# A change to a kernel

A Trainium2 kernel in raw Bass. Each change is traced through the code before it is run; then its result is given, and at the end why.

## The inputs

From the reference program:

~~~python
D_MODEL = 1024
BATCH = 1
SEQ = 128
DEPTH = 2
DEC_BATCH = 1
DEC_SEQ = 1024
PAST_LEN = 128
GRID_W = 64
N_BRANCH = 3
NA_HEADS = 8
NA_HEAD_DIM = 64
NA_WIDTH = NA_HEADS * NA_HEAD_DIM
NA_WIN_ROWS = 8
NA_WIN_COLS = 16
FNET_GROUPS = 4
FNET_GROUP_DIM = 128
FNET_WIDTH = FNET_GROUPS * FNET_GROUP_DIM
DIFF_HEADS = 4
DIFF_QK_DIM = 64
DIFF_V_DIM = 2 * DIFF_QK_DIM
DIFF_WIDTH = DIFF_HEADS * DIFF_V_DIM
BRANCH_WIDTH = 512
IN_WIDTH = 4 * NA_WIDTH + 2 * FNET_WIDTH + 4 * DIFF_WIDTH + N_BRANCH * D_MODEL
ROPE_BASE = 10000.0
EPS = 1e-6
Q_BLOCK = 128
NEG_INF = -1e30
kernel_name = "hybrid_diffusion_na_fnet_diffattn_step"
F32 = jnp.float32
_drawn_inputs = setup_inputs
def setup_inputs(seed: int = 0) -> dict:
    key = jax.random.key(seed)
    ks = jax.random.split(key, 24)
    n = jax.random.normal
    D = D_MODEL
    return {
        "x_prompt": n(ks[0], (BATCH, SEQ, D), F32),
        "x_sample": n(ks[1], (DEC_BATCH, DEC_SEQ, D), F32),
        "cache_na_k": n(ks[2], (DEC_BATCH, DEPTH, NA_HEADS, PAST_LEN, NA_HEAD_DIM), F32),
        "cache_na_v": n(ks[3], (DEC_BATCH, DEPTH, NA_HEADS, PAST_LEN, NA_HEAD_DIM), F32),
        "cache_diff_k": n(ks[4], (DEC_BATCH, DEPTH, DIFF_HEADS, PAST_LEN, 2 * DIFF_QK_DIM), F32),
        "cache_diff_v": n(ks[5], (DEC_BATCH, DEPTH, DIFF_HEADS, PAST_LEN, DIFF_V_DIM), F32),
        "c": n(ks[6], (DEC_BATCH, D), F32),
        "c_ctx": n(ks[7], (D,), F32),
        "norm_g": 1.0 + 0.02 * n(ks[8], (DEPTH, D), F32),
        "w_mod": 0.5 * D ** -0.5 * n(ks[9], (DEPTH, D, 3 * D), F32),
        "b_mod": 0.01 * n(ks[10], (DEPTH, 3 * D), F32),
        "w_in": D ** -0.5 * n(ks[11], (DEPTH, D, IN_WIDTH), F32),
        "na_rpb": 0.1 * n(ks[12], (DEPTH, NA_HEADS, 2 * NA_WIN_ROWS - 1, 2 * NA_WIN_COLS - 1), F32),
        "fnet_w": FNET_WIDTH ** -0.5 * n(ks[13], (DEPTH, FNET_WIDTH, FNET_WIDTH), F32),
        "diff_lq1": 0.1 * n(ks[14], (DEPTH, DIFF_QK_DIM), F32),
        "diff_lk1": 0.1 * n(ks[15], (DEPTH, DIFF_QK_DIM), F32),
        "diff_lq2": 0.1 * n(ks[16], (DEPTH, DIFF_QK_DIM), F32),
        "diff_lk2": 0.1 * n(ks[17], (DEPTH, DIFF_QK_DIM), F32),
        "diff_subln_g": 1.0 + 0.02 * n(ks[18], (DEPTH, DIFF_V_DIM), F32),
        "w_branch": BRANCH_WIDTH ** -0.5 * n(ks[19], (DEPTH, N_BRANCH, BRANCH_WIDTH, D), F32),
        "w_out": D ** -0.5 * n(ks[20], (DEPTH, D, D), F32),
        "final_g": 1.0 + 0.02 * n(ks[21], (D,), F32),
    }
def setup_inputs(seed=0):
    import zlib
    import numpy as np
    out = dict(_drawn_inputs(seed))
    spreads = {}
    factors = {'cache_na_k': 6.031,
     'cache_na_v': 5.075,
     'cache_diff_k': 4.796,
     'cache_diff_v': 4.496,
     'norm_g': 2.93,
     'b_mod': 4.14,
     'na_rpb': 39.32,
     'diff_lq1': 4.379,
     'diff_lk1': 5.297,
     'diff_lq2': 4.386,
     'diff_lk2': 6.101,
     'diff_subln_g': 8.0,
     'final_g': 7.519}
    for name, (base, spread) in spreads.items():
        noise = np.random.default_rng([zlib.crc32(name.encode()), seed]).standard_normal(out[name].shape)
        drawn = base * np.exp(spread * noise) if base else spread * noise
        out[name] = jnp.asarray(drawn.astype(out[name].dtype))
    for name, factor in factors.items():
        out[name] = (out[name] * factor).astype(out[name].dtype)
    return out
~~~

## The kernel

This version passes the check below. Parts that the changes do not touch are left out, as marked.

~~~python
import math
from collections import namedtuple
import numpy as np
import concourse.bass as bass
from concourse import mybir
F32 = mybir.dt.float32
F32R = mybir.dt.float32r
ALU = mybir.AluOpType
ACT = mybir.ActivationFunctionType
AX = mybir.AxisListType
P = 128
DEPTH = 2
D = 1024
KT = D // P
TL = 1024
TC = 128
T = TL + TC
TILES = T // P
LT = TL // P
CH = 384
NC = T // CH
PAST = 128
GW = 64
FIN_GROUPS = ((0, 2), (2, 6), (6, TILES))
WIN = 8
HEADS = 4
BW = 512
BK = BW // P
EPS = 1e-6
MODS = 3 * KT
# ... lines 31 to 40 stand in the diff
    at = {"na": (0, 2, 4, 6), "df": (11, 14, 16, 18)}[ph][p]
    out = []
    for kind in kinds:
        if kind == "g":
            out.append(("g", l, "", at))
            at += 1
        else:
            out.append((kind, l, ph, p + 1))
    return out
def plan():
    out = []
    for l in range(DEPTH):
        for ph in ("na", "fn", "df"):
            if ph == "fn":
                out += [(r, l, ph, m) for r in "uzw" for m in range(HEADS)]
                continue
            out += [(r, l, ph, 0) for r in "qkv"]
            for p in range(HEADS):
                out += [("z", l, ph, p)] + fillers(l, ph, p)
        out += [("b", l, "", i) for i in range(3 * KT)]
        out += [("o", l, "", m) for m in range(KT)]
    return out
def in_units(c):
    return c[0] in "qkvg" or (c[0] == "z" and c[2] != "fn")
STREAM = plan()
CHUNK = {c: i for i, c in enumerate(STREAM)}
SPLIT = STREAM
SPLIT_NO = {c: i for i, c in enumerate(SPLIT)}
JOBS = [c for c in SPLIT if not in_units(c) and c[0] != "o"]
JOB_NO = {c: i for i, c in enumerate(JOBS)}
# ... lines 71 to 73 left out
JOB_BEFORE = {c: next((x for x in JOBS[i - 1::-1] if bank_group(x) == bank_group(c)), None) if i else None
              for i, c in enumerate(JOBS)}
UNIT_JOBS = [c for c in SPLIT if in_units(c)]
UNIT_NO = {c: i for i, c in enumerate(UNIT_JOBS)}
PLAIN_NO = {c: i for i, c in enumerate(c for c in UNIT_JOBS if c[0] != "z")}
ZGATE_NO = {c: i for i, c in enumerate(c for c in UNIT_JOBS if c[0] == "z")}
def gate_no(c):
    return c[1] * 3 * KT + c[3]
def na_steps(l, p):
    units = [(c, n) for c in fillers(l, "na", p) for n in range(NC)]
    more, steps = len(units) - TILES, []
    for t in range(TILES):
        steps.append([units.pop(0) for _ in range(2 if t < more else 1)])
# ... lines 87 to 89 left out
def df_steps(l, h):
# ... lines 91 to 93 left out
    for t in range(TILES):
        steps.append([units.pop(0) for _ in range(2 if t in two else 1)])
    return steps
def df_banks(h, y, x):
    units, turned, out = [y, x, y, x], [], []
    for t, of in enumerate(df_steps(0, h)[1:]):
        two, pv = len(of) > 1, t % 2 or t == LT
        units += [x, y][:len(of)]
        turned.append(y)
        out.append(x if two else y)
# ... lines 104 to 112 left out
def unit_banks():
    banks, before = {}, {}
    for l in range(DEPTH):
        for ph in ("na", "df"):
            order = [((r, l, ph, 0), n, 3 * i + n if i < 2 else (6, 7, 0)[n]) for i, r in enumerate("qkv") for n in range(NC)]
            for p in range(HEADS):
                z = ("z", l, ph, p)
                if ph == "na":
                    order += [(z, n, 2 + n % 2) for n in range(NC)]
                    order += [(c, n, 2 + (i + 1) % 2) for i, (c, n) in enumerate(sum(na_steps(l, p), []))]
# ... lines 123 to 148 left out
def build(nc, x_in, cache_na_k, cache_na_v, cache_diff_k, cache_diff_v, cvec, norm_g, w_mod,
          b_mod, w_in, rpb, fnet_w, lams, subln_g, w_branch, w_out, final_g, rope, dft_c, dft_x, dft_t,
          y_out, new_na_k, new_na_v, new_diff_k, new_diff_v, xs_dram, outs_dram, gates_dram):
    base = (nc.sbuf_base + 31) // 32 * 32
    TB = T * 4
    TILE_B = P * 4
# ... lines 155 to 162 left out
    keep = Place(base)
    hhi = keep("hhi", [P, KT, T], F32R)
    hlo = keep("hlo", [P, KT, T], F32R)
    wraw = keep("wraw", [P, 2, KT, P])
    whi = keep("whi", [P, 2, KT, P], F32R)
    wlo = keep("wlo", [P, 2, KT, P], F32R)
    ident = keep("ident", [P, P])
    ones = keep("ones", [P, P])
    eps = keep("eps", [P, 1])
    gcol = keep("gcol", [P, DEPTH, KT])
    fgcol = keep("fgcol", [P, KT])
    bcol = keep("bcol", [P, DEPTH, MODS])
    subg = keep("subg", [P, DEPTH])
    modr = keep("modr", [P, MODS, 2])
    mul_a = keep("mul_a", [P, KT, 2])
    mul_g = keep("mul_g", [P, KT, 2])
    neglam = keep("neglam", [P, DEPTH])
    lprod = keep("lprod", [P, DEPTH, 2])
    lexp = keep("lexp", [P, DEPTH, 2])
    cth = keep("cth", [P, KT, 2])
    craw = keep("craw", [P, KT, 2])
    y0 = keep.at
    arena0 = y0 + KT * TB
    TK = T + PAST
    pl = Place(arena0)
    xT = pl("xT", [P, KT, T])
    ysum = nc.alloc_sbuf_tensor_at("ysum", [P, KT, T], F32, offset=arena0)
    sq = pl("sq", [P, 2, T])
    rstd = pl("rstd", [P, T])
    tn = pl("tn", [P, 2, T])
# ... lines 193 to 199 stand in the diff
    kraw = pl("kraw", [P, TK])
    vT = pl("vT", [P, T])
    high_at = pl.at
    qh = pl("qh", [P, T], F32R)
    ql = pl("ql", [P, T], F32R)
    kh = pl("kh", [P, TK], F32R)
    kl = pl("kl", [P, TK], F32R)
    vhi = pl("vhi", [P, TILES + 1, P], F32R)
    vlo = pl("vlo", [P, TILES + 1, P], F32R)
    vraw = pl("vraw", [P, P])
    gst_at = pl.at
    gst = pl("gst", [P, T])
    zs_at = pl.at
    zs = pl("zs", [P, T])
    obuf = pl("obuf", [P, T])
    stat = pl("stat", [P, 2, 8])
    na_at = pl.at
    gst2 = pl("gst2", [P, T])
    bias_free = pl.at
    bias = pl("bias", [P, 2, 2, BIAS_W])
    mraw = pl("mraw", [P, KT, P])
    sn = pl("sn", [P, 2, 4 * P])
    pth = pl("pth", [P, 2, 4, 2, P], F32R)
    ptl = pl("ptl", [P, 2, 4, 2, P], F32R)
    csilp = pl("csilp", [P, KT, 32])
    mrow4 = pl("mrow4", [P, P])
    fold4 = pl("fold4", [P, 2])
# ... lines 227 to 248 left out
    tab_t.append(pl("tab_t3", [P, 4, HK + 2]))
    tab_x = pl("tab_x", [P, 2, P])
    uT = pl("uT", [P, 2, T])
    fout = nc.alloc_sbuf_tensor_at("fout", [P, 2, T], F32, offset=pl.at - 2 * TB)
    f_tiles = [high_at + k * TB for k in range(6)] + [pl.at, pl.at + TB]
    low = Place(high_at + 6 * TB)
# ... lines 255 to 257 left out
    pl.at += 2 * TB
    ft = pl("ft", [P, T])
    xcs.append(pl("xcs1", [P, 2, P]))
# ... lines 261 to 269 left out
    def branch_tiles(name, first):
        return [nc.alloc_sbuf_tensor_at(f"{name}{k}", [P, T], F32R, offset=a) for k, a in enumerate(first)]
    fhi, flo = branch_tiles("fhi", f_tiles[:HEADS]), branch_tiles("flo", f_tiles[HEADS:])
    omh = [branch_tiles("omh0", (high_at, high_at + 2 * TB, base, base + TB)),
           branch_tiles("omh1", [base + (4 + k) * TB for k in range(BK)]),
           branch_tiles("omh2", [y0 + k * TB for k in range(BK)])]
    oml = [branch_tiles("oml0", (high_at + TB, high_at + 3 * TB, base + 2 * TB, base + 3 * TB)),
           branch_tiles("oml1", [base + (8 + k) * TB for k in range(BK)]),
           branch_tiles("oml2", [y0 + (BK + k) * TB for k in range(BK)])]
    pl = Place(arena0 + KT * TB)
# ... lines 280 to 287 left out
    res_at = [y0 + i * 2 * KT * TILE_B for i in range(4)] + [arena0 + KT * TB + i * 2 * KT * TILE_B for i in range(2)]
    wres_hi = [nc.alloc_sbuf_tensor_at(f"wres_hi{i}", [P, KT, P], F32R, offset=a) for i, a in enumerate(res_at)]
    wres_lo = [nc.alloc_sbuf_tensor_at(f"wres_lo{i}", [P, KT, P], F32R, offset=a + KT * TILE_B) for i, a in enumerate(res_at)]
# ... lines 291 to 295 left out
    early = [nc.alloc_sbuf_tensor_at(f"early{k}", [P, T], F32, offset=a)
             for k, a in enumerate((raw_at, raw_at + TB, raw_at + 2 * TB, zs_at))]
    def branch_raw(i):
        return early[i][:] if i < BK else oraw[:, i % 2, :]
    lamraw = nc.alloc_sbuf_tensor_at("lamraw", [P, DEPTH, 4, 64], F32, offset=y0 + 2 * KT * MOD_GROUP * TILE_B)
    lammul = nc.alloc_sbuf_tensor_at("lammul", [P, DEPTH, 2, 64], F32, offset=y0 + 2 * KT * MOD_GROUP * TILE_B + DEPTH * 4 * 64 * 4)
    ps = nc.alloc_psum_tensor("ps", [P, 8, 512], F32)
# ... lines 303 to 307 left out
    names = """setup_load m_load0 m_load1 m_load2 m_load3 x_in0 x_in1 x_in2 x_in3 mrow_done mrow_copied mod_folded mod_added ones_ready setup_done sq_paired sq_summed w_load0 w_load1 w_hi w_lo w_used
# ... lines 309 to 315 left out
    S = namedtuple("Semaphores", names)(*[nc.alloc_semaphore(n) for n in names])
    w_load, o_load, x_load = (S.w_load0, S.w_load1), (S.o_load0, S.o_load1), (S.x_load0, S.x_load1, S.x_load2, S.x_load3)
    m_load = (S.m_load0, S.m_load1, S.m_load2, S.m_load3)
# ... lines 319 to 359 left out
    with nc.Block() as block:
        @block.sync
        def _(sp):
# ... lines 363 to 387 left out
                if kind == "g":
                    sp.wait_ge(*unit_evac(c, NC - 1))
                    src = na_gates[p % 2] if p < GATES_NA else gst
                    sp.dma_start(gates_dram[p], src[:]).then_inc(S.g_store, 16)
                if kind in "kv":
                    out = {"na": (new_na_k, new_na_v), "df": (new_diff_k, new_diff_v)}[ph]["kv".index(kind)]
                    src = kraw[:, TL + PAST:] if kind == "k" else vT[:, TL:]
                    sp.wait_ge(*unit_evac(c, NC - 1))
                    sp.dma_start(out[l, p], src).then_inc(S.k_store, 16)
            def mod_to(n_end):
                while mods[0] < n_end:
                    i = mods[0]
                    if i:
                        sp.wait_ge(S.mr_used, i)
                    sp.dma_start(mraw[:], w_mod[late_mod(i)]).then_inc(S.mr_load, 16)
                    mods[0] += 1
            def cached(l, ph, p, n):
                ck, cv = {"na": (cache_na_k, cache_na_v), "df": (cache_diff_k, cache_diff_v)}[ph]
                if p:
                    sp.wait_ge(S.x_split, 2 * n)
                sp.dma_start(kraw[:, TL:TL + PAST], ck[l, p]).then_inc(S.kc_load, 16)
                if p:
                    sp.wait_ge(S.vc_lo, n)
                sp.dma_start(vraw[:], cv[l, p]).then_inc(S.vc_load, 16)
            for out, src in ((craw[:], cvec), (gcol[:], norm_g), (bcol[:], b_mod), (subg[:], subln_g), (fgcol[:], final_g)):
                sp.dma_start(out, src).then_inc(S.setup_load, 16)
            sp.dma_start(lamraw[:], lams.rearrange("(o a) b c -> o a b c", o=1).broadcast_to([P, DEPTH, 4, 64])
# ... lines 415 to 423 stand in the diff
                weights_to(CHUNK["q", l, "na", 0] + 3)
                if l:
                    sp.wait_ge(S.store, 16 * NC)
                sp.wait_ge(S.h_ready, KT + l * NC * KT)
                cached(l, "na", 0, 2 * HEADS * l)
                sp.dma_start(bias[:, 0], rpb[l, 0]).then_inc(S.bias_load, 16)
                for r in "qkv":
                    keep_streaming((r, l, "na", 0))
                for p in range(HEADS):
                    n, u = 2 * HEADS * l + p, l * HEADS + p
                    weights_to(CHUNK["z", l, "na", p] + 3)
                    if p + 1 < HEADS:
                        cached(l, "na", p + 1, n + 1)
                        if p:
                            sp.wait_ge(S.na_b, u * 2 * TILES)
                        sp.dma_start(bias[:, (p + 1) % 2], rpb[l, p + 1]).then_inc(S.bias_load, 16)
                    for j, c in enumerate(fillers(l, "na", p)):
                        weights_to(CHUNK[c] + 3)
                        if l + 1 < DEPTH:
                            mod_to(MOD_STEPS * p + (3, 4, 6, 7, 8)[j])
                        keep_streaming(c)
                        if p == HEADS - 1 and j == 0:
                            sp.wait_ge(S.x_split, 2 * (n + 1))
                            sp.wait_ge(S.v_done, 3 * (n + 1))
                            sp.wait_ge(S.vc_lo, n + 1)
                            sp.wait_ge(S.k_store, 32 * (n + 1))
                            sp.wait_ge(S.na_b, u * 2 * TILES)
# ... lines 451 to 498 left out
                def result(n, half):
                    ms = slice(half * KT // 2, (half + 1) * KT // 2)
# ... lines 501 to 549 left out
        def _(pe):
            mm = nc.tensor.matmul
            def job(c, mhi, mlo, rows_ready=None, between={}):
                s, at, kt = SPLIT_NO[c], 3 * bank_group(c), chunk_k(c)
                mhi, mlo = ([of[k] if c[0] in "bw" else of[:, k, :] for k in range(kt)] for of in (mhi, mlo))
# ... lines 555 to 568 left out
            def unit(c, n, k0=0, k1=KT):
                s, bank = SPLIT_NO[c], BANK[c, n]
                if k0 == 0:
# ... lines 572 to 575 left out
                for k in range(k0, k1):
# ... lines 577 to 579 left out
                if k1 == KT:
                    x.then_inc(unit_done(c, n)[0], 1)
            def first_units(l, k0=0, k1=KT):
                cs = [("q", l, "na", 0), ("k", l, "na", 0)]
                if k0 == 0:
                    for c in cs:
                        pe.wait_ge(S.w_lo, SPLIT_NO[c] + 1)
                for k, c in [(k, c) for k in range(k0, min(k1, QK_TOGETHER)) for c in cs] + [
                        (k, c) for c in cs for k in range(max(k0, QK_TOGETHER), k1)]:
                    pe.wait_ge(S.h_ready, KT * l + k + 1)
                    for s in (SPLIT_NO[c],):
                        for a, b in ((whi, hhi), (whi, hlo), (wlo, hhi)):
                            for n in range(NC):
                                x = mm(ps[:, BANK[c, n], 0:CH], a[:, s % 2, k, :], b[:, k, n * CH:(n + 1) * CH],
                                       start=(k == 0 and a is whi and b is hhi), stop=(k == KT - 1 and a is wlo))
                                if k == KT - 1 and a is wlo:
                                    x.then_inc(unit_done(c, n)[0], 1)
            def transposed(bank, srcs):
                for j, src in enumerate(srcs):
                    x = nc.tensor.transpose(ps[:, bank, j * P:(j + 1) * P], src, ident[:])
                return x
            def values_to_rows(n, v, i, bank):
                pe.wait_ge(*unit_evac(v, (1, 2, 2)[i]))
                transposed(bank, [vT[:, t * P:(t + 1) * P] for t in range(4 * i, min(4 * i + 4, TILES))]
                           ).then_inc(S.v_done, 1)
            def score(outs, t, k0, k1):
                for i, (a, b) in enumerate(((qh, kh), (qh, kl), (ql, kh))):
                    for e, out in outs:
                        r = slice(64 * e, 64 * e + 64)
                        x = mm(out, a[r, t * P:(t + 1) * P], b[r, k0:k1], start=(i == 0), stop=(i == 2))
                return x
            def modulation(i):
                pe.wait_ge(S.mr_load, 16 * (i + 1))
                if i:
                    pe.wait_ge(S.mr_added, i)
                for k in range(KT):
                    r = slice(32 * (k % 4), 32 * (k % 4) + 32)
                    x = mm(ps[r, 5, 0:P], csilp[:, k, :], mraw[:, k, :], start=(k < 4), stop=(k >= 4))
                x.then_inc(S.mr_used, 1)
            def modulation_sums(i):
# ... lines 620 to 626 stand in the diff
                    r = slice(32 * (k % 4), 32 * (k % 4) + 32)
                    x = mm(ps[r, 6 + i % 2, :].rearrange("p (c n) -> p c n", n=P), csilp[:, k, :], wmod0[i][:, :, k, :],
                           start=(k < 4), stop=(k >= 4))
                x.then_inc(S.mrow_done, 1)
            def first_modulation_sums(i):
                pe.wait_ge(S.mrow_copied, i + 1)
                for j in range(MOD_GROUP):
                    x = mm(ps[:, 6 + i % 2, 2 * j:2 * j + 2], mrow[:, i % 2, j * P:(j + 1) * P], fold4[:], start=True, stop=True)
                x.then_inc(S.mod_folded, 1)
            def sum_squares(l, n):
                pe.wait_ge(S.sq_added, (l * NC + n + 1) * (KT - 1))
                mm(ps[:, 5, 0:CH], ones[:], csqs[:], start=True, stop=True).then_inc(S.ss_done, 1)
            def out_unit(l, n, m, k0=0, k1=KT):
                s, bank, i = SPLIT_NO["o", l, "", m], 6 + m % 2, out_no(l, n, m)
                if k0 == 0:
                    if n == 0:
                        pe.wait_ge(S.w_lo, s + 1)
                    if n or m >= 2:
                        pe.wait_ge(S.out_evac, i - 1)
                hi, lo = halves(s)
                for k in range(k0, k1):
                    if n == 0 and m < 2:
                        pe.wait_ge(S.y_lo, KT * l + k + 1)
                    for a, b in ((hi, hhi), (hi, hlo), (lo, hhi)):
                        x = mm(ps[:, bank, 0:CH], a[:, k, :], b[:, k, n * CH:(n + 1) * CH],
                               start=(k == 0 and a is hi and b is hhi), stop=(k == KT - 1 and a is lo))
                if k1 == KT:
                    x.then_inc(out_unit_done(l, n, m)[0], 1)
            pe.wait_ge(S.ones_ready, 1)
            for i in range(KT // 2):
                pe.wait_ge(S.sq_paired, i + 1)
                for n in range(NC):
# ... lines 659 to 674 stand in the diff
                    pe.wait_ge(S.h_ready, KT + KT)
                    unit(q, 0, 0, 5)
                    sum_squares(l - 1, NC - 1)
                    unit(q, 0, 5, KT)
                    pe.wait_ge(S.h_ready, KT + 2 * KT)
                    unit(q, 1)
                    unit(k, 0)
                    unit(k, 1)
                    pe.wait_ge(S.rstd_ready, 1 + NC * l)
                    for i, c in [(i, c) for i in range(QK_TOGETHER) for c in (q, k)] + [
                            (i, c) for c in (q, k) for i in range(QK_TOGETHER, KT)]:
                        pe.wait_ge(S.h_ready, KT + 2 * KT + i + 1)
                        unit(c, 2, i, i + 1)
                for i in range(NC):
                    unit(("v", l, "na", 0), i)
                for p in range(HEADS):
                    n, u = 2 * HEADS * l + p, l * HEADS + p
                    u0 = u * 2 * TILES
                    z, v = ("z", l, "na", p), ("v", l, "na", p)
                    def scores(t):
                        if t:
                            pe.wait_ge(S.na_b, u0 + 2 * t)
                        if t == LT:
                            x = score([(e, ps[:, e, 0:P]) for e in range(2)], t, TL + PAST, TK)
                        elif t == LT - 1:
                            x = score([(e, ps[:, e, 0:3 * P]) for e in range(2)], t, TL - 2 * P, TL + PAST)
                        else:
                            k0, k1 = na_tiles(t)[0] * P, (t + 2) * P
                            score([(e, ps[:, e, 0:k1 - k0]) for e in range(2)], t, k0, k1)
                            x = score([(e, ps[:, e, k1 - k0:k1 - k0 + PAST]) for e in range(2)], t, TL, TL + PAST)
# ... lines 705 to 712 left out
                    def values(t):
# ... lines 714 to 717 left out
                        for j, vtile in enumerate(tiles):
# ... lines 719 to 736 left out
                    for t, units in enumerate(na_steps(l, p)):
# ... lines 738 to 750 left out
                def pair(g, j):
# ... lines 752 to 759 left out
                    for i, t in enumerate((j, j + 4) if j < 4 else (8,)):
# ... lines 761 to 765 left out
                def over_tokens(g):
                    n = l * HEADS + g
                    pe.wait_ge(S.folded, n * 5 + 4)
                    for i, bank in enumerate((3, 4, 5, 6)):
# ... lines 770 to 783 left out
                if l + 1 < DEPTH:
                    pe.wait_ge(S.mr_added, LATE_MODS)
# ... lines 786 to 815 left out
                for h in range(HEADS):
# ... lines 817 to 820 left out
                    def scores(t):
# ... lines 822 to 825 left out
                        else:
                            for b, (k0, k1) in enumerate(((0, 512), (512, 1024), (1024, 1152))):
                                x = score([(m, ps[:, 3 * m + b, 0:k1 - k0]) for m in range(2)], t, k0, k1)
                        x.then_inc(S.df_s, 2)
                    def probs_t(t, g):
# ... lines 831 to 835 left out
                        for j, kt in enumerate(tiles):
                            x = nc.tensor.transpose(ps[:, DF_TURN_BANK[h][t], j * P:(j + 1) * P], e1[:, t % 2, kt * P:(kt + 1) * P], ident[:])
                        x.then_inc(S.df_pt, 1)
                    def values(pair):
                        w = 2 * P if pair < 4 else P
                        tiles = [*range(LT), TILES] if pair < 4 else [LT]
                        for j, vtile in enumerate(tiles):
# ... lines 843 to 864 left out
                    for t, units in enumerate(steps[1:]):
# ... lines 866 to 909 left out
        def _(act):
# ... lines 911 to 927 left out
            def evacuate(c, n):
                kind, l, ph, p = c
                src, cols = ps[:, BANK[c, n], 0:CH], slice(n * CH, (n + 1) * CH)
# ... lines 931 to 990 left out
            def chunk_norms(l, n):
                u = l * NC + n
                act.wait_ge(S.ss_done, 2 + u)
                if n:
                    act.wait_ge(*((S.y_ready, n * KT) if l else (S.h_ready, KT + n * KT)))
                fn(crstd[:], ps[:, 5, 0:CH], ACT.Ln, bias=eps[:, 0:1], scale=1.0 / D)
                act.drain()
                fn(crstd[:], crstd[:], ACT.Exp, scale=-0.5).then_inc(S.rstd_ready, 1)
            def chunk_high(n, m):
                i = n * KT + m
                act.wait_ge(S.t_ready, KT + i + 1)
                act.wait_ge(*out_unit_done(0, n, KT - 1))
                for a, b, j in parts(n):
                    x = fn(hhi[:, m, n * CH + a:n * CH + b], ctn[:, i % 2, a:b], ACT.Identity, bias=modr[:, m, j:j + 1])
                x.then_inc(S.hi_ready, 1)
            act.wait_ge(S.setup_load, 16 * 6)
            fn(cth[:], craw[:], ACT.Tanh, scale=0.5).then_inc(S.cth_ready, 1)
            act.wait_ge(S.lprod_ready, 1)
            fn(lexp[:], lprod[:], ACT.Exp).then_inc(S.cth_ready, 1)
            for m in range(KT):
                squares(m)
            def token_norms():
                act.wait_ge(S.ss_done, 1)
                fn(by_chunk(rstd[:]), group(0), ACT.Ln, bias=eps[:, 0:1], scale=1.0 / D)
                act.drain()
                fn(rstd[:], rstd[:], ACT.Exp, scale=-0.5).then_inc(S.rstd_ready, 1)
            def modulation_copy(i):
                act.wait_ge(S.mrow_done, i + 1)
                if i >= 2:
                    act.wait_ge(S.mod_folded, i - 1)
# ... lines 1021 to 1028 stand in the diff
                    for m in range(KT):
                        chunk_high(NC - 1, m)
                        if m in (3, 4):
                            evacuate(("q", l, "na", 0), m - 3)
                        if m in (6, 7):
                            evacuate(("k", l, "na", 0), m - 6)
# ... lines 1035 to 1043 stand in the diff
                        x.then_inc(S.hi_ready, 1)
                for r in "qk":
                    for i in range(NC - 1 if l else 0, NC):
                        evacuate((r, l, "na", 0), i)
                act.drain()
                query_high()
                key_high(2 * HEADS * l)
                for i in range(NC):
                    evacuate(("v", l, "na", 0), i)
                for p in range(HEADS):
                    n, u = 2 * HEADS * l + p, l * HEADS + p
                    u0 = u * 2 * TILES
                    z = ("z", l, "na", p)
                    def exps(t, e):
                        nk = P * len(na_tiles(t))
                        act.wait_ge(S.na_b, u0 + 2 * t + e + 1)
                        fn(sn[:, e, 0:nk], sn[:, e, 0:nk], ACT.Exp, bias=stat[:, e, 1:2],
                           accum_out=stat[:, e, 3:4]).then_inc(S.na_e, 1)
                    def highs(t, e):
                        n = len(na_tiles(t))
                        act.wait_ge(S.na_pt, u0 + 2 * t + e + 1)
                        if e == 0 and t >= 2:
                            act.wait_ge(S.na_pv, TILES * u + t - 1)
                        fn(pth[:, t % 2, 0:n, e, :], ps[:, 6 + e, 0:n * P].rearrange("p (t n) -> p t n", n=P), ACT.Copy
                           ).then_inc(S.na_pth, 1)
                    if p:
                        act.wait_ge(S.na_pv, TILES * u)
                    cached_high(n)
# ... lines 1072 to 1081 left out
                    for t, units in enumerate(na_steps(l, p)):
# ... lines 1083 to 1097 left out
                def forward(g):
                    u_in = projected("u", l, "fn", g)
                    grid = uT[:, g % 2, 0:TL].rearrange("p (r c) -> p c r", c=GW)
                    for i, (a, b) in enumerate(((0, 24), (24, 48), (48, GW))):
# ... lines 1102 to 1109 left out
                def over_tokens(g):
# ... lines 1111 to 1121 left out
                    act.drain()
# ... lines 1123 to 1156 left out
                def head_norm(u):
# ... lines 1158 to 1161 left out
                    act.drain()
# ... lines 1163 to 1172 left out
                for h in range(HEADS):
# ... lines 1174 to 1213 left out
                    for t, units in enumerate(steps[1:]):
# ... lines 1215 to 1265 left out
        def _(dve):
# ... lines 1267 to 1272 left out
            dve.drain()
            v.tensor_reduce(lprod[:], lammul[:], AX.X, ALU.add).then_inc(S.lprod_ready, 1)
            dve.wait_ge(S.cth_ready, 2)
            v.scalar_tensor_tensor(out=cth[:], in0=cth[:], scalar=1.0, in1=craw[:], op0=ALU.add, op1=ALU.mult)
            v.tensor_tensor(neglam[:], lexp[:, :, 1], lexp[:, :, 0], ALU.subtract)
            dve.drain()
            v.tensor_scalar(csilp[:, :, 0:2], cth[:], 0.5, None, ALU.mult)
            dve.wait_ge(S.setup_done, 1)
            v.tensor_tensor(fold4[:], ident[:, 0:2], ident[:, 32:34], ALU.add)
            dve.drain()
            for j in (64, 96):
                x = v.tensor_tensor(fold4[:], fold4[:], ident[:, j:j + 2], ALU.add)
                dve.drain()
            x.then_inc(S.csilp_ready, 1)
            for l in range(DEPTH):
                lam_init = 0.8 - 0.6 * math.exp(-0.3 * l)
                v.tensor_scalar(neglam[:, l:l + 1], neglam[:, l:l + 1], -lam_init, None, ALU.add)
                v.tensor_scalar(subg[:, l:l + 1], subg[:, l:l + 1], 1.0 - lam_init, None, ALU.mult)
            def scale_factors(l, k0, k1):
                for j in range(2):
                    x = v.scalar_tensor_tensor(out=mul_a[:, k0:k1, j], in0=modr[:, KT + k0:KT + k1, j], scalar=1.0,
                                               in1=gcol[:, l, k0:k1], op0=ALU.add, op1=ALU.mult)
                return x
            def chunk_scaled(n, m):
                i = n * KT + m
                for a, b, j in parts(n):
                    x = v.scalar_tensor_tensor(out=ctn[:, i % 2, a:b], in0=xT[:, m, n * CH + a:n * CH + b],
                                               scalar=mul_a[:, m, j:j + 1], in1=crstd[:, a:b], op0=ALU.mult, op1=ALU.mult)
                x.then_inc(S.t_ready, 1)
            def chunk_input(n, m):
                i = n * KT + m
                dve.drain()
                if m == 0:
                    dve.wait_ge(S.rstd_ready, 2 + n)
                    chunk_scaled(n, 0)
                if m + 1 < KT:
                    chunk_scaled(n, m + 1)
                dve.wait_ge(S.hi_ready, KT + i + 1)
                for a, b, j in parts(n):
                    x = v.scalar_tensor_tensor(out=hlo[:, m, n * CH + a:n * CH + b], in0=ctn[:, i % 2, a:b],
                                               scalar=modr[:, m, j:j + 1], in1=hhi[:, m, n * CH + a:n * CH + b].bitcast(F32),
                                               op0=ALU.add, op1=ALU.subtract)
                x.then_inc(S.h_ready, 1)
            def chunk_result(n, m):
                if m == 0:
                    dve.drain()
                    dve.wait_ge(S.rstd_ready, 2 + NC + n)
                x = xT[:, m, n * CH:(n + 1) * CH]
                v.scalar_tensor_tensor(out=x, in0=x, scalar=fgcol[:, m:m + 1], in1=crstd[:], op0=ALU.mult, op1=ALU.mult
                                       ).then_inc(S.y_ready, 1)
            def gate_factors():
# ... lines 1324 to 1339 stand in the diff
                        x = v.scalar_tensor_tensor(out=tn[:, m % 2, a:b], in0=xT[:, m, a:b], scalar=mul_a[:, m, j:j + 1],
                                                   in1=rstd[:, a:b], op0=ALU.mult, op1=ALU.mult)
                    x.then_inc(S.t_ready, 1)
                def h_low(m):
                    dve.wait_ge(S.hi_ready, m + 1)
                    for j, (a, b) in enumerate(((0, TL), (TL, T))):
                        x = v.scalar_tensor_tensor(out=hlo[:, m, a:b], in0=tn[:, m % 2, a:b], scalar=modr[:, m, j:j + 1],
                                                   in1=hhi[:, m, a:b].bitcast(F32), op0=ALU.add, op1=ALU.subtract)
# ... lines 1348 to 1355 stand in the diff
                    gate_factors()
# ... lines 1357 to 1372 stand in the diff
                    _, _, ph, p = c
                    to = (df_zs[p % 2] if ph == "df" else zs)[:, n * CH:(n + 1) * CH]
                    dve.wait_ge(S.z_tanh, NC * ZGATE_NO[c] + n + 1)
                    v.scalar_tensor_tensor(out=to, in0=to, scalar=1.0, in1=ps[:, BANK[c, n], 0:CH],
                                           op0=ALU.add, op1=ALU.mult).then_inc(S.z_evac, 1)
                def value_low(n, i, bank):
                    a, b = 4 * i, min(4 * i + 4, TILES)
                    dve.wait_ge(S.v_hi, 3 * n + i + 1)
                    v.tensor_tensor(vlo[:, a:b, :], ps[:, bank, 0:(b - a) * P].rearrange("p (t n) -> p t n", n=P),
                                    vhi[:, a:b, :].bitcast(F32), ALU.subtract).then_inc(S.v_lo, 1)
                for p in range(HEADS):
                    n, u = 2 * HEADS * l + p, l * HEADS + p
                    u0 = u * 2 * TILES
                    z = ("z", l, "na", p)
                    def biased(t, e):
                        nk, at = P * len(na_tiles(t)), bias_at(t)
                        dve.wait_ge(S.na_s, u0 + 2 * t + e + 1)
                        if t:
                            dve.wait_ge(S.na_pt, u0 + 2 * (t - 1) + e + 1)
                        v.tensor_tensor_reduce(out=sn[:, e, 0:nk], in0=ps[:, e, 0:nk], in1=bias[:, p % 2, e, at:at + nk], scale=1.0,
                                               scalar=-3.0e38, op0=ALU.add, op1=ALU.max, accum_out=stat[:, e, 0:1])
                        dve.drain()
                        v.tensor_scalar(stat[:, e, 1:2], stat[:, e, 0:1], -1.0, None, ALU.mult).then_inc(S.na_b, 1)
                    def normed(t, e):
                        st = stat[:, e]
                        nk = P * len(na_tiles(t))
                        dve.wait_ge(S.na_e, u0 + 2 * t + e + 1)
                        v.reciprocal(st[:, 4:5], st[:, 3:4])
                        dve.drain()
# ... lines 1402 to 1408 left out
                    def gated(t):
# ... lines 1410 to 1412 left out
                        for e in range(2):
                            r = slice(64 * e, 64 * e + 64)
# ... lines 1415 to 1428 left out
                    for t in range(TILES):
# ... lines 1430 to 1436 left out
                        if l + 1 < DEPTH and t < MOD_STEPS:
                            i = MOD_STEPS * p + t
                            dve.wait_ge(S.mr_done, i + 1)
                            of, at = late_mod(i)
                            if i == KT:
                                gate_factors()
                            v.tensor_scalar(modr[:, at, :], ps[:, 5, P:P + 2], bcol[:, of, at:at + 1], None, ALU.add
                                            ).then_inc(S.mr_added, 1)
                        gated(t)
                def folds(g):
                    n = l * HEADS + g
                    for j in range(4):
# ... lines 1449 to 1451 left out
                        v.tensor_tensor(xsum[:, j].rearrange("p a b -> p (a b)"), lo, hi, ALU.add)
# ... lines 1453 to 1456 left out
                def over_tokens(g):
# ... lines 1458 to 1460 left out
                    for i in range(2):
# ... lines 1462 to 1466 left out
                        v.tensor_tensor(ft[:, TL - 2 * first - i:TL // 2:-2], ps[:, bank, first:HK],
                                        qsb[:, i, first:HK], ALU.add).then_inc(S.q_done, 1)
                def fn_gate(m):
                    dve.wait_ge(S.th_ready, l * HEADS + m + 1)
                    v.scalar_tensor_tensor(out=by_chunk(fzs[m][:]), in0=by_chunk(fzs[m][:]), scalar=1.0,
                                           in1=group(bank_group(("z", l, "fn", m))), op0=ALU.add, op1=ALU.mult
# ... lines 1473 to 1494 left out
                def gated_head(u):
                    dve.drain()
                    v.tensor_tensor(obuf[:], obuf[:], df_zs[u % 2][:], ALU.mult).then_inc(S.out_ready, 1)
                def rotated(x, part):
                    dve.drain()
# ... lines 1500 to 1505 left out
                    else:
                        v.tensor_tensor(x[:, 0:TL], xc[:, 0:TL], xr[:, 0:TL], ALU.add).then_inc(S.rope_done, 1)
# ... lines 1508 to 1512 left out
                for h in range(HEADS):
# ... lines 1514 to 1521 left out
                    def scaled_e2(t):
# ... lines 1523 to 1526 left out
                        dve.drain()
                        v.tensor_scalar(e2[:, 0:nk], e2[:, 0:nk], st[:, 5:6], neglam[:, l:l + 1], ALU.mult, ALU.mult)
                    def combined(t):
                        st = stat[:, t % 2]
                        nk = TC if t == LT else TL + PAST
                        dve.drain()
                        v.scalar_tensor_tensor(out=e1[:, t % 2, 0:nk], in0=e1[:, t % 2, 0:nk], scalar=st[:, 4:5],
                                               in1=e2[:, 0:nk], op0=ALU.mult, op1=ALU.add).then_inc(S.df_p, 1)
                    def lows(t, g):
                        dve.wait_ge(S.df_pth, u * (3 * LT + 1) + 3 * t + g + 1)
                        w = min(4, TILES - 4 * g) if t < LT else 1
                        at = (slice(None), slice(4 * g, 4 * g + w), slice((t % 2) * P, (t % 2 + 1) * P))
# ... lines 1539 to 1561 left out
                    turns = {1: "q0", 2: "q1", 3: "q2", 4: "q3 k0", 5: "k1", 6: "k2", 7: "k3"} if h + 1 < HEADS else {}
# ... lines 1563 to 1587 left out
                for i in range(3 * KT):
# ... lines 1589 to 1599 left out
                    v.scalar_tensor_tensor(out=by_chunk(out), in0=by_chunk(gth[:, i % 3, :]), scalar=1.0,
                                           in1=group(bank_group(("b", l, "", i))), op0=ALU.add, op1=ALU.mult
                                           ).then_inc(S.dve_evac, 1)
                    if b:
                        dve.drain()
                        v.tensor_tensor(ysum[:, m, :], ysum[:, m, :], out, ALU.add).then_inc(S.y_added, 1)
# ... lines 1606 to 1613 left out
                if l + 1 < DEPTH:
                    scale_factors(l + 1, 0, KT)
                for n in range(NC):
                    for m in range(KT):
# ... lines 1618 to 1620 left out
                        for a, b, j in parts(n):
                            x = v.scalar_tensor_tensor(out=xT[:, m, n * CH + a:n * CH + b], in0=ps[:, 6 + m % 2, a:b],
                                                       scalar=mul_g[:, m, j:j + 1], in1=xold[:, i % 4, a:b],
                                                       op0=ALU.mult, op1=ALU.add)
# ... lines 1625 to 1631 left out
        def _(pool):
# ... lines 1633 to 1643 left out
            def add_squares(l, n, m):
# ... lines 1645 to 1647 left out
                g_.tensor_tensor(csqs[:], csqs[:], csq[:, m % 2, :], ALU.add).then_inc(S.sq_added, 1)
            g_.memset(ident[:], 0.0)
            pool.drain()
            g_.affine_select(out=ident[:], in_=ident[:], compare_op=ALU.not_equal, fill=1.0, base=0,
# ... lines 1652 to 1731 left out
def window_tables(na_rpb):
# ... lines 1733 to 1735 left out
    for t in (0, 1, LT - 1):
# ... lines 1737 to 1741 left out
        at = slice(bias_at(t), bias_at(t) + len(tiles) * P)
# ... lines 1743 to 1753 left out
def heads_rows(a, of):
    return np.ascontiguousarray(a.reshape(1, DEPTH, HEADS * of, P // of, TC).transpose(0, 1, 2, 4, 3))
def kernel(x_prompt, x_sample, cache_na_k, cache_na_v, cache_diff_k, cache_diff_v, c, c_ctx, norm_g, w_mod, b_mod,
# ... lines 1757 to 1762 left out
    ins = {
# ... lines 1764 to 1768 left out
        "w_mod": by_chunks(arr(w_mod)), "b_mod": arr(b_mod).reshape(DEPTH, MODS, P).transpose(2, 0, 1), "w_in": by_chunks(arr(w_in)),
# ... lines 1770 to 1780 left out
    args = [nc.dram_tensor(n, a.shape, F32, kind="ExternalInput").ap() for n, a in ins.items()]
    args += [nc.dram_tensor(n, s, F32, kind="ExternalOutput").ap() for n, s in outs.items()]
    args.append(nc.dram_tensor("xs_dram", (NC, KT, P, CH), F32, kind="Internal").ap())
    args.append(nc.dram_tensor("outs_dram", (3, BK, P, T), F32, kind="Internal").ap())
    args.append(nc.dram_tensor("gates_dram", (3 * KT, P, T), F32, kind="Internal").ap())
# ... lines 1786 to 1792 left out
~~~

## The check

Each version is built for the chip and then run in the instruction-level simulator with its race detector on. The run must end, and the outputs must be finite and agree with the reference within bounds. A version can fail by a data race, a semaphore race, a deadlock, NaN or inf, wrong values, a read of memory that it has not written, or a refusal by the build. The simulator fills memory that was never written with NaN and refuses most reads of bytes that still belong to an earlier tile.

## Change 1, to the kernel above

~~~diff
--- before.py
+++ after.py
@@ -31,10 +31,11 @@
 ROUTE = {"z": "dve", "u": "act", "w": "dve", "b": "dve"}
 MOD_GROUP = 4
 QK_TOGETHER = 5
+FIRST_BLOCKS = ((0, 1), (1, 3), (3, 5), (5, 8))
 RES_AHEAD = 3
 BEHIND = {2: (0,), 3: (1,), 4: (2,), 5: (3, 4), 6: (5,), 7: (6, 7)}
-MOD_ORDER = (0, 2, 1, 3)
-LATE_MODS = MODS - len(MOD_ORDER) * MOD_GROUP + MODS
+FIRST_MODS = [(2 * i, 2 * i + 1, KT + 2 * i, KT + 2 * i + 1) for i in range(KT // 2)]
+LATE_MODS = MODS - 2 * KT + MODS
 MOD_STEPS = LATE_MODS // HEADS
 def fillers(l, ph, p):
     kinds = {"na": ("qkgvg", "qkgvg", "qkgvg", "ggggg"), "df": ("qgkgvg", "qkgvg", "qkgvg", "gggggg")}[ph][p]
@@ -193,7 +194,8 @@
     mrow = pl("mrow", [P, 2, MOD_GROUP * P])
     assert pl.at <= nc.sbuf_usable_end
     wmod0 = [nc.alloc_sbuf_tensor_at(f"wmod{i}", [P, MOD_GROUP, KT, P], F32, offset=a)
-             for i, a in enumerate((y0, y0 + KT * MOD_GROUP * TILE_B, base + KT // 2 * TB, base + (KT + KT // 2) * TB))]
+             for i, a in enumerate((y0, y0 + KT * MOD_GROUP * TILE_B, base + KT // 2 * TB))]
+    wmod0.append(wmod0[0])
     pl = Place(y0)
     raw_at = pl.at
     qraw = pl("qraw", [P, T])
@@ -415,9 +417,12 @@
                          ).then_inc(S.setup_load, 16)
             for i, arrived in enumerate(x_arrived):
                 sp.dma_start(xT[:, 2 * i:2 * i + 2, :], x_in[2 * i:2 * i + 2].rearrange("k p t -> p k t")).then_inc(arrived, 16)
-            for i, g in enumerate(MOD_ORDER):
-                sp.dma_start(wmod0[i][:], w_mod[0, g * MOD_GROUP:(g + 1) * MOD_GROUP].rearrange("c p k n -> p c k n")
-                             ).then_inc(m_load[i], 16)
+            for i, of in enumerate(FIRST_MODS):
+                if i == 3:
+                    sp.wait_ge(S.mrow_done, 1)
+                for j in (0, 2):
+                    sp.dma_start(wmod0[i][:, j:j + 2], w_mod[0, of[j]:of[j] + 2].rearrange("c p k n -> p c k n")
+                                 ).then_inc(m_load[i], 16)
                 if i == 0:
                     weights_to(2)
             for l in range(DEPTH):
@@ -620,7 +625,7 @@
                 pe.wait_ge(S.mr_copied, i + 1)
                 mm(ps[:, 5, P:P + 2], mrow4[:], fold4[:], start=True, stop=True).then_inc(S.mr_done, 1)
             def first_modulation(i):
-                pe.wait_ge(m_load[i], 16)
+                pe.wait_ge(m_load[i], 32)
                 if i >= 2:
                     pe.wait_ge(S.mod_added, i - 1)
                 for k in range(KT):
@@ -659,16 +664,10 @@
                     x = mm(ps[:, n, 0:CH], ones[:], (sq, tn)[i % 2][:, 0, n * CH:(n + 1) * CH], start=(i == 0), stop=(i == KT // 2 - 1))
                 x.then_inc(S.sq_summed if i < KT // 2 - 1 else S.ss_done, 1)
             pe.wait_ge(S.csilp_ready, 1)
-            first_modulation(0)
-            first_modulation(1)
-            first_modulation_sums(0)
-            first_modulation_sums(1)
-            first_units(0, 0, 2)
-            first_modulation(2)
-            first_modulation(3)
-            first_modulation_sums(2)
-            first_modulation_sums(3)
-            first_units(0, 2, KT)
+            for i, (k0, k1) in enumerate(FIRST_BLOCKS):
+                first_modulation(i)
+                first_modulation_sums(i)
+                first_units(0, k0, k1)
             for l in range(DEPTH):
                 if l:
                     q, k = ("q", l, "na", 0), ("k", l, "na", 0)
@@ -1021,8 +1020,6 @@
                 fn(mrow[:, i % 2, :], ps[:, 6 + i % 2, :], ACT.Copy).then_inc(S.mrow_copied, 1)
             split_to(2)
             token_norms()
-            modulation_copy(0)
-            modulation_copy(1)
             for l in range(DEPTH):
                 if l:
                     chunk_norms(l - 1, NC - 1)
@@ -1035,9 +1032,8 @@
                     act.wait_ge(S.store, 16 * NC)
                 else:
                     for m in range(KT):
-                        if m == KT // 2:
-                            modulation_copy(2)
-                            modulation_copy(3)
+                        if m % 2 == 0:
+                            modulation_copy(m // 2)
                         act.wait_ge(S.t_ready, m + 1)
                         for j, (a, b) in enumerate(((0, TL), (TL, T))):
                             x = fn(hhi[:, m, a:b], tn[:, m % 2, a:b], ACT.Identity, bias=modr[:, m, j:j + 1])
@@ -1324,16 +1320,18 @@
                 return v.tensor_scalar(mul_g[:], modr[:, 2 * KT:, :], 0.25, None, ALU.mult)
             def first_modulation(i):
                 dve.wait_ge(S.mod_folded, i + 1)
-                at = slice(MOD_ORDER[i] * MOD_GROUP, (MOD_ORDER[i] + 1) * MOD_GROUP)
-                for j in range(2):
-                    x = v.tensor_tensor(modr[:, at, j], ps[:, 6 + i % 2, j:2 * MOD_GROUP:2], bcol[:, 0, at], ALU.add)
+                for c in (0, 2):
+                    at = slice(FIRST_MODS[i][c], FIRST_MODS[i][c] + 2)
+                    for j in range(2):
+                        x = v.tensor_tensor(modr[:, at, j], ps[:, 6 + i % 2, 2 * c + j:2 * c + 4:2], bcol[:, 0, at], ALU.add)
                 x.then_inc(S.mod_added, 1)
+                dve.drain()
+                scale_factors(0, 2 * i, 2 * i + 2)
             for i in range(KT // 2):
                 dve.wait_ge(S.sq_ready, 2 * i + 2)
                 pair = (sq, tn)[i % 2]
                 v.tensor_tensor(pair[:, 0, :], pair[:, 0, :], pair[:, 1, :], ALU.add).then_inc(S.sq_paired, 1)
             first_modulation(0)
-            first_modulation(1)
             for l in range(DEPTH):
                 def scaled(m):
                     for j, (a, b) in enumerate(((0, TL), (TL, T))):
@@ -1348,8 +1346,6 @@
                     x.then_inc(S.h_ready, 1)
                 if l == 0:
                     dve.drain()
-                    scale_factors(0, 0, KT // 2)
-                    dve.drain()
                     dve.wait_ge(S.rstd_ready, 1)
                     scaled(0)
                 else:
@@ -1357,16 +1353,13 @@
                     for i in range(KT):
                         chunk_input(NC - 1, i)
                 for m in range(0 if l else KT):
-                    late = m + 1 == KT // 2
+                    late = m % 2 and m + 1 < KT
                     if m + 1 < KT and not late:
                         dve.drain()
                         scaled(m + 1)
                     h_low(m)
                     if late:
-                        first_modulation(2)
-                        first_modulation(3)
-                        dve.drain()
-                        scale_factors(0, KT // 2, KT)
+                        first_modulation((m + 1) // 2)
                         dve.drain()
                         scaled(m + 1)
                 def silu_unit(c, n):
~~~

### Trace

1. The hunks, in order.
   - Constants: `FIRST_BLOCKS` and `FIRST_MODS` are new and `MOD_ORDER` goes. `LATE_MODS` is rewritten.
   - Buffers: `wmod0` keeps three tensors, and `wmod0[3]` becomes `wmod0[0]`.
   - SP: two DMAs per group on `m_load[i]`, and a wait `mrow_done >= 1` before group 3.
   - PE: waits for `m_load[i]` at 32, and runs four rounds of modulation, sums and units (banks 6/7, then 0 to 5).
   - ACT: the two early copies go, and `modulation_copy(m // 2)` runs at each even m.
   - DVE: `first_modulation(i)` adds two column pairs and scales two `mul_a` columns. Calls move to m = 1, 3, 5.

2. Constants. `LATE_MODS` was 24 - 16 + 24 = 32 and is 24 - 16 + 24 = 32, so `MOD_STEPS` stays 8. `FIRST_MODS` is (0,1,8,9), (2,3,10,11), (4,5,12,13), (6,7,14,15). That covers chunks 0 to 15 once, the same set that groups 0 to 3 covered. The body of `late_mod` is left out; the range it must cover is unchanged.

3. Addresses. One `wmod` tensor is 4*8*512 = 16384 bytes per partition. `wmod0[0]` holds y0 to y0+16384 and `wmod0[1]` runs to y0+32768, where `lamraw` starts. `wmod0[2]` starts at base + 4*4608 = base+18432 and ends at base+34816, inside `hhi[:, 4:8]`. Nothing is staged in `hlo` any more.

4. Does the reload of `wmod0[0]` overwrite weights still being read? SP runs `sp.wait_ge(S.mrow_done, 1)` before both DMAs of group 3. The increment sits on the last matmul of `first_modulation(0)`, and the Trainium skill's TensorE page states that matmuls start and complete in program order. All eight reads are therefore over. PE reads the new contents only after `m_load[3]` reaches 32.

5. Does anything else use y0 to y0+16384 during that time? `qraw`, `kraw`, `vT` and the start of `qh` lie there. SP's `cached(l, "na", 0, ...)` waits `h_ready >= 8`, and ACT evacuates q only after its eight-trip loop. Trip m = 6 of that loop contains `modulation_copy(3)`, which needs `mrow_done` 4, so the last read of `wmod0[3]` precedes both.

6. Do two DMAs on one semaphore let a wait pass early? Each adds 16 and the only printed wait is for 32, the total ever added to `m_load[i]`. Only two full completions meet it. The DMA guide's warning about partial fills concerns a wait below the total in flight.

7. Does ACT write `hhi[:, 4]` while PE still reads `wmod0[2]`? At m = 4 ACT first runs `modulation_copy(2)`, which has `act.wait_ge(S.mrow_done, i + 1)` = 3. That count arrives on the last matmul reading `wmod0[2]`. Columns 5 to 7 follow on the same queue. PE's first two blocks read only k = 0, 1, 2, below the staged range.

8. First round, for deadlock.
   - SP has issued x, groups 0 to 2 and `weights_to(2)` before it can block.
   - PE does modulation 0 (`mrow_done` 1), then waits `mrow_copied` 1.
   - ACT, after `token_norms`, runs `modulation_copy(0)` at m = 0 before waiting `t_ready` 1, so the copy comes.
   - PE raises `mod_folded` to 1. DVE adds, scales, and gives `t_ready` 1 then 2.
   - ACT gives `hi_ready` 1, DVE `h_ready` 1, and PE's block (0,1) needs exactly `h_ready` 1.

9. That block also waits `w_lo >= 2` before modulation 1, where formerly both early modulations came first. Weight chunks 0 and 1 are loaded, and ACT's `split_to(2)` precedes everything here. The writer of `wlo` is in lines left out; no printed DVE instruction before the loop waits on modulation 1 to produce it.

10. Second round. DVE at m = 1 is late: `h_low(1)` needs `hi_ready` 2, which ACT gives from `t_ready` 2. DVE then waits `mod_folded` 2. PE, past `h_ready` 1, gives `mrow_done` 2; ACT at m = 2 copies before its `t_ready` 3 wait; PE folds; DVE scales and calls `scaled(2)`. Block (1,3) needs `h_ready` 3, which comes from `h_low(2)` at m = 2 with no further modulation.

11. The rest. At m = 3 DVE waits `mod_folded` 3 while PE needed only `h_ready` 3. Block (3,5) needs `h_ready` 5, from m = 4. At m = 5 DVE waits `mod_folded` 4, and ACT copies at m = 6. At m = 7 `late` is false since 8 < 8 fails, and `h_low(7)` gives `h_ready` 8. Group 3's DMA was released after round 0. No cycle appears.

12. PSUM banks. Modulation 2 writes bank 6 after `mod_added >= 1` and modulation 3 writes bank 7 after `mod_added >= 2`; DVE's increment now rides the last of four adds on that bank, in its FIFO queue. ACT's read of the bank precedes the fold through `mrow_copied`. `modulation_copy(2)` overwrites `mrow[:, 0]` only after `mod_folded` 1. The q and k groups hold banks 0 to 5, so starts in banks 6 and 7 clear none of their written bits.

13. Unit ranges. With `QK_TOGETHER` = 5, blocks (0,1), (1,3), (3,5) take only the first list. Block (5,8) has an empty first list and runs q then k for 5, 6, 7. Each k is used once, start falls at k = 0 and stop at k = 7.

14. Column mapping. The fold puts chunk j at columns 2j and 2j+1. For c = 0, `2*c+j:2*c+4:2` gives 0,2 or 1,3; for c = 2 it gives 4,6 or 5,7. Each is two elements, matching `bcol[:, 0, at]` with `at` = 2i.. or 8+2i... The DMA halves load the same chunks, and `[P, 2, 8, 128]` matches the source.

15. Same-engine reads on DVE. `dve.drain()` separates the `modr` adds from `scale_factors`. Another drain precedes `scaled(0)`, and the late branch drains before `scaled(m + 1)`. `mul_a` columns 2i and 2i+1 serve `scaled(2i)` and `scaled(2i+1)`, so none is read unwritten.

16. Does `tn` get overwritten early? In a late trip `scaled(m + 1)` follows `h_low(m)`. In trip m = 2, `scaled(3)` rewrites `tn[:, 1]`, whose ACT read is covered by the `hi_ready` 2 wait in `h_low(1)`. ACT reads `modr[:, m]` after `t_ready` m+1, issued behind the drained adds.

17. Weighing. No fault follows from the printed lines. The riskiest new access is the reload into `wmod0[0]`, closed by `sp.wait_ge(S.mrow_done, 1)`; next is `wmod0[2]` under `hhi[:, 4:8]`, closed by `modulation_copy(2)` before the m = 4 write. The residue is in unseen lines, such as another use of `MOD_ORDER` or the producer of `w_lo`. The forecast is a pass.

Verdict before the run: it passes the check (chance of passing: 90 in 100).

### Result

The version passed the check.

## Why change 1 passed

A near version failed with a data race:

~~~text
RaceCondition: Single-core race (core 0)
WRITE(hlo_50) without proper synchronization with prior op WRITE(wmod3_78) that updates m_load3 to 16, but this WRITE only waited on m_load3 >= 0. The prior op is SDMA packets on HWDGE queue of SP (qSPDynamicHW) engines 0,1,2,3,4,5,6,7,8,9,10,11,12,13,14,15 (#18 on engine 0).
Prior Instruction I-208 :  SP DMACopy out=[dt.float32@wmod3_78_set:[[4096, 128], [1024, 2], [1, 1024]]] in=[dt.float32@w_mod_set+786432:[[1024, 128], [131072, 2], [1, 1024]]] queue=qSPDynamicHW mode=Copy oob_is_err=True cce_op=AluOpType.bypass single_packet=False ant_dge_precooked=True  update:S[m_load3]+=16
[cut]
~~~

From that version to this one:

~~~diff
--- before.py
+++ after.py
@@ -195,5 +195,6 @@
     assert pl.at <= nc.sbuf_usable_end
     wmod0 = [nc.alloc_sbuf_tensor_at(f"wmod{i}", [P, MOD_GROUP, KT, P], F32, offset=a)
-             for i, a in enumerate((y0, y0 + KT * MOD_GROUP * TILE_B, base + KT // 2 * TB, base + (KT + KT // 2) * TB))]
+             for i, a in enumerate((y0, y0 + KT * MOD_GROUP * TILE_B, base + KT // 2 * TB))]
+    wmod0.append(wmod0[0])
     pl = Place(y0)
     raw_at = pl.at
@@ -418,4 +419,6 @@
                 sp.dma_start(xT[:, 2 * i:2 * i + 2, :], x_in[2 * i:2 * i + 2].rearrange("k p t -> p k t")).then_inc(arrived, 16)
             for i, of in enumerate(FIRST_MODS):
+                if i == 3:
+                    sp.wait_ge(S.mrow_done, 1)
                 for j in (0, 2):
                     sp.dma_start(wmod0[i][:, j:j + 2], w_mod[0, of[j]:of[j] + 2].rearrange("c p k n -> p c k n")
~~~

The easiest place to break was where the fourth weight group is staged. `late = m % 2 and m + 1 < KT` moves group 3's modulation to trip m = 5, after `h_low(4)` has written `hlo[:, 4]`.

The near version still staged group 3 at `base + (KT + KT // 2) * TB`. `hhi` fills the first KT * TB bytes, so that address is the start of `hlo[:, 4]`. Its message pairs a write of `hlo` with the DMA into `wmod3`. The source offset 786432 is 6 * 131072, so this is the half loading chunks 6 and 7. The writer "only waited on m_load3 >= 0"; it is likely `h_low(4)`. In the kernel before the change, `modulation_copy(3)` and `first_modulation(3)` both came before column 4, so the load and its reads were over.

Here `wmod0.append(wmod0[0])` takes the group out of `hlo`. `sp.wait_ge(S.mrow_done, 1)` holds the reload until `first_modulation(0)` has finished reading. The increment sits on its last matmul, and the Trainium skill's TensorE page says matmuls complete in program order. `wmod0[2]` may stay in `hhi`: ACT runs `modulation_copy(2)` before it writes `hhi[:, 4]`.

The rule that a write over a DMA's destination must be ordered after that DMA comes from the message.

The trace in hindsight. The forecast was right. Steps 3, 4 and 7 decided it: nothing is staged in `hlo`, the reload waits for `mrow_done` 1, and `hhi[:, 4]` is written only behind `modulation_copy(2)`. Step 5 closes the later users of the same bytes. Recounted: 16384 bytes per `wmod` tensor, base+18432 to base+34816 for `wmod0[2]`, `m_load` total 32, `h_ready` 1, 3, 5 and 8 for the four blocks.

Step 3 noted the move out of `hlo` without saying what it prevents. Steps 9 and 17 left open the left-out producer of `wlo` and another use of `MOD_ORDER`; the pass settles both for the check. It settles nothing about a chip run, which is not run.

To carry over. When loads or their consumers are spread later through a loop, compare each staging buffer's address with what every earlier trip now writes, and find the wait that ends the load and its reads before that write.
